# A change to a kernel

A Trainium2 kernel in raw Bass. Each change is traced through the code before it is run; then its result is given, and at the end why.

## The inputs

From the reference program:

~~~python
D_MODEL = 1024
BATCH = 1
SEQ = 512
DEPTH = 1
DEC_BATCH = 8
DEC_SEQ = 4
PAST_LEN = 4096
PAGE_SIZE = 128
N_HEADS_M = 4
HEAD_DIM_M = 256
D_MLSTM = N_HEADS_M * HEAD_DIM_M
MLSTM_CHUNK = 64
POOL_WINDOWS = (2, 4, 8, 16)
N_POOL_GROUPS = 4
POOL_GROUP_DIM = 128
D_POOL = N_POOL_GROUPS * POOL_GROUP_DIM
POOL_BUF = 15
N_EXPERTS = 16
N_EXPERT_GROUPS = 4
EXPERTS_PER_GROUP = N_EXPERTS // N_EXPERT_GROUPS
TOP_K = 2
D_EXPERT = 512
N_IN = 4 * D_MLSTM + 2 * N_HEADS_M + D_POOL + 2 * D_MODEL
ALPHA = (2 * DEPTH) ** 0.25
BETA = (8 * DEPTH) ** -0.25
LN_EPS = 1e-5
kernel_name = "xlstm_pool_moe_hybrid_step"
_drawn_inputs = setup_inputs
def setup_inputs(seed: int = 0) -> dict:
    key = jax.random.key(seed)
    ks = jax.random.split(key, 24)
    nrm = jax.random.normal
    H, dh = N_HEADS_M, HEAD_DIM_M
    forget_bias = jnp.linspace(3.0, 6.0, H)[None, :] + 0.1 * nrm(ks[7], (DEPTH, H))
    input_bias = 0.1 * nrm(ks[8], (DEPTH, H))
    return {
        "x_prompt": nrm(ks[0], (BATCH, SEQ, D_MODEL), jnp.float32),
        "x_sample": nrm(ks[1], (DEC_BATCH, DEC_SEQ, D_MODEL), jnp.float32),
        "state_C": nrm(ks[2], (DEPTH, DEC_BATCH, H, dh, dh), jnp.float32) * dh ** -0.5,
        "state_n": 0.5 * nrm(ks[3], (DEPTH, DEC_BATCH, H, dh), jnp.float32),
        "state_m": 0.5 * nrm(ks[4], (DEPTH, DEC_BATCH, H), jnp.float32),
        "state_pool": nrm(ks[5], (DEPTH, DEC_BATCH, POOL_BUF, D_POOL), jnp.float32),
        "w_in": nrm(ks[6], (DEPTH, D_MODEL, N_IN), jnp.float32) * D_MODEL ** -0.5,
        "b_gate": jnp.concatenate([input_bias, forget_bias], axis=-1).astype(jnp.float32),
        "hn_gain": 1.0 + 0.02 * nrm(ks[9], (DEPTH, H, dh), jnp.float32),
        "w_pool": nrm(ks[10], (DEPTH, N_POOL_GROUPS, POOL_GROUP_DIM, POOL_GROUP_DIM), jnp.float32) * POOL_GROUP_DIM ** -0.5,
        "pool_scale": 1.0 + 0.1 * nrm(ks[11], (DEPTH, D_POOL), jnp.float32),
        "w_proj_a": nrm(ks[12], (DEPTH, D_MLSTM, D_MODEL), jnp.float32) * D_MLSTM ** -0.5,
        "w_proj_b": nrm(ks[13], (DEPTH, D_POOL, D_MODEL), jnp.float32) * D_POOL ** -0.5,
        "w_out": nrm(ks[14], (DEPTH, D_MODEL, D_MODEL), jnp.float32) * (BETA * D_MODEL ** -0.5),
        "ln1_g": 1.0 + 0.02 * nrm(ks[15], (DEPTH, D_MODEL), jnp.float32),
        "ln1_b": 0.02 * nrm(ks[16], (DEPTH, D_MODEL), jnp.float32),
        "ln2_g": 1.0 + 0.02 * nrm(ks[17], (DEPTH, D_MODEL), jnp.float32),
        "ln2_b": 0.02 * nrm(ks[18], (DEPTH, D_MODEL), jnp.float32),
        "w_router": nrm(ks[19], (D_MODEL, N_EXPERTS), jnp.float32) * D_MODEL ** -0.5,
        "b_router": 0.01 * nrm(ks[20], (N_EXPERTS,), jnp.float32),
        "w_e_gate": nrm(ks[21], (DEPTH, N_EXPERTS, D_MODEL, D_EXPERT), jnp.float32) * D_MODEL ** -0.5,
        "w_e_up": nrm(ks[22], (DEPTH, N_EXPERTS, D_MODEL, D_EXPERT), jnp.float32) * D_MODEL ** -0.5,
        "w_e_down": nrm(ks[23], (DEPTH, N_EXPERTS, D_EXPERT, D_MODEL), jnp.float32) * (BETA * D_EXPERT ** -0.5),
    }
def setup_inputs(seed=0):
    import zlib
    import numpy as np
    out = dict(_drawn_inputs(seed))
    spreads = {}
    factors = {}
    for name, (base, spread) in spreads.items():
        noise = np.random.default_rng([zlib.crc32(name.encode()), seed]).standard_normal(out[name].shape)
        drawn = base * np.exp(spread * noise) if base else spread * noise
        out[name] = __import__('jax').numpy.asarray(drawn.astype(out[name].dtype))
    for name, factor in factors.items():
        out[name] = (out[name] * factor).astype(out[name].dtype)
    return out
~~~

## The kernel

This version passes the check below. Parts that the changes do not touch are left out, as marked.

~~~python
from contextlib import ExitStack
import concourse.bass as bass
from concourse import mybir
ALU = mybir.AluOpType
ACT = mybir.ActivationFunctionType
F32 = mybir.dt.float32
F32R = mybir.dt.float32r
BF16 = mybir.dt.bfloat16
I32 = mybir.dt.int32
U32 = mybir.dt.uint32
AX = mybir.AxisListType
P = 128
DM = 1024
SEQ, DB, DT = 512, 8, 4
NS = DB * DT
N = SEQ + NS
PT = SEQ // P
NT = PT + 1
HALF = N // 2
H, DH = 4, 256
# ... lines 21 to 23 left out
VW = DH + 2
# ... lines 25 to 29 left out
ROWS = [P] * PT + [NS]
CONST = {}
def _const_columns():
    at = 0
    for name, width in (("ident", P), ("causal", P), ("causal_s", NS), ("seq_of", DB * NS), ("head_sel", H * P),
# ... lines 35 to 40 left out
C_O, C_U, C_O3, C_GA0, C_PB, C_PA0, C_MIX, C_WO, C_MOE = 12, 15, 17, 18, 20, 22, 23, 32, 36
RAW_SLOTS, SPLIT_SLOTS, MOE_SLOTS, EXPERT_SLOTS = 3, 3, 6, 4
CHUNK = 2048
def _wide_order():
    order = [("X", i) for i in range(NT)] + [("G",)]
    def head(h):
        return [("Q", h, 0), ("Q", h, 1), ("K", h, 0), ("K", h, 1), ("V", h), ("W", h)]
# ... lines 48 to 60 left out
Z = _wide_order()
# ... lines 62 to 66 left out
H_PER_HEAD = 18
S_ROWS = NS // 4
# ... lines 69 to 82 left out
def build(nc, consts, x_prompt, x_sample, state_C, state_n, state_m, state_pool, w_in, b_gate, hn_gain, w_pool,
# ... lines 84 to 126 left out
    sil = keep("sil", [H, NS + DB])
    col = keep("col", [P, 3, NT, H])
    sb40 = keep("sb40", [P, H, NS + DB])
# ... lines 130 to 134 left out
    nn = keep("nn", [NS, DH])
# ... lines 136 to 141 left out
    rsx = keep("rsx", [P, 1])
# ... lines 143 to 163 left out
    XT_END, HT_END = r_xt + 2 * XW * 4, r1
# ... lines 165 to 170 left out
    qt, kt, kw = lay(r1, r1 + 13568, ("qt", [P, 2, N], F32), ("kt", [P, 2, SEQ + P], F32), ("kw", [P, PT, DH], F32))
    ve, kwm, pb, ps_ = lay(r1 + 13568, r_moe, ("ve", [P, NT, VW], F32), ("kwm", [P, 2, DH], F32),
                           ("pb", [P, 1280], F32), ("ps_", [NS, NS], F32))
    bm, smk, qm, cp, cb, hh = lay(r_moe, end, ("bm", [P, H, N], F32), ("smk", [P, H, DB, NS], F32),
                                  ("qm", [P, 2, DB, NS], F32), ("cp", [P, 2, VW], F32),
                                  ("cb", [P, DB, 2, VW], F32), ("hh", [P, NT, DH], F32))
# ... lines 177 to 197 left out
    x1, lng, lnb = lay(r_xt, XT_END, ("x1", [P, NT, DM], F32), ("lng", [P, DM], F32), ("lnb", [P, DM], F32))
# ... lines 199 to 227 left out
    ya, ybk = lay(r_moe, end, ("ya", [P, NT, DM], F32), ("ybk", [P, NT, DM], F32))
    psum = ctx.enter_context(nc.psum_tensor("psum", [P, 8, 512], F32))
    def wide(j):
        return psum[:, 2 * (j % 2):2 * (j % 2) + 2, :]
    def narrow(j):
        return psum[:, 4 + j % 2, :]
    def halves(j):
        return wide(j)[:, :, 0:HALF]
# ... lines 236 to 244 left out
    z_done, t_done, h_done = sem("z_done"), sem("t_done"), sem("h_done")
    z_free = [sem("z_free0"), sem("z_free1")]
# ... lines 247 to 264 left out
    xt_done, xgh_ok, xgl_ok, w_used, sig_ok, hs_ok, hi_done, hth_ok, htl_ok, ya_ok, yd_ok, y_out = (
        sem(n) for n in ("xt_done", "xgh_ok", "xgl_ok", "w_used", "sig_ok", "hs_ok", "hi_done", "hth_ok",
                         "htl_ok", "ya_ok", "yd_ok", "y_out"))
    g_in = [sem("g_in0"), sem("g_in1")]
# ... lines 269 to 272 left out
    fin_ok, v2_ok, r2_ok, c2_ok, n2_ok, g2_ok = (sem(n) for n in ("fin_ok", "v2_ok", "r2_ok", "c2_ok", "n2_ok", "g2_ok"))
    def z_room(eng, j):
        if j >= 2:
            eng.wait_ge(z_free[j % 2], j // 2)
    def z_evacuated(eng, j):
        eng.wait_ge(z_free[j % 2], j // 2 + 1)
# ... lines 279 to 295 left out
    def chunk_end(c):
        if c < C_O:
            return Z[(("Q", c // 3, 1), ("K", c // 3, 1), ("W", c // 3))[c % 3]]
        if c < C_U:
            return Z["O", 2 * (c - C_O) + 1]
        if c < C_O3:
            return Z["U", 2 * (c - C_U) + 1]
# ... lines 303 to 312 left out
    def dense_split_hi(eng, c):
        eng.wait_ge(raw_in[c % RAW_SLOTS], 16 * (c // RAW_SLOTS + 1))
        if c >= SPLIT_SLOTS:
            eng.wait_ge(z_done, chunk_end(c - SPLIT_SLOTS) + 1)
        nc.scalar.copy(split_hi[:, c % SPLIT_SLOTS, :], raw[:, c % RAW_SLOTS, :]).then_inc(w_hi, 1)
    def out_split_hi(eng):
        eng.wait_ge(raw_in[(C_WO + 3) % RAW_SLOTS], 16 * ((C_WO + 3) // RAW_SLOTS + 1))
        eng.wait_ge(w_lo, C_WO + 2)
        nc.scalar.copy(last_hi[:], raw[:, (C_WO + 3) % RAW_SLOTS, :]).then_inc(w_hi, 1)
# ... lines 322 to 326 left out
    def dense_split_lo(eng, c):
        eng.wait_ge(w_hi, c + 1)
        slot = c % SPLIT_SLOTS
        nc.vector.tensor_tensor(split_lo[:, slot, :], raw[:, c % RAW_SLOTS, :], split_hi[:, slot, :].bitcast(F32),
                                ALU.subtract).then_inc(w_lo, 1)
# ... lines 332 to 342 left out
    def _(sp):
# ... lines 344 to 351 left out
        def load_state(h):
            for dt in range(2):
                src = state_C[0][:, h, dt * P:(dt + 1) * P, :].rearrange("b p e -> p b e")
                sp.dma_start(cb[:, :, dt, 0:DH], src).then_inc(c_in, 16)
        def store_prompt_state(h):
            sp.wait_ge(cp_ok, h + 1)
            sp.dma_start(C_prompt[0, 0, h].rearrange("(t p) e -> p t e", p=P), cp[:, :, 0:DH]).then_inc(cp_out, 16)
        def store_sample_state(h):
            sp.wait_ge(c_upd, h + 1)
            for dt in range(2):
                sp.dma_start(C_sample[0][:, h, dt * P:(dt + 1) * P, :].rearrange("b p e -> p b e"),
                             cb[:, :, dt, 0:DH]).then_inc(c_out, 16)
        sp.dma_start(cst[:, 0:P], consts[:, 0:P]).then_inc(id_in, 16)
        for i in range(PT):
            sp.dma_start(xn[:, i, :], x_prompt[0, i * P:(i + 1) * P, :]).then_inc(x_in[i], 16)
        sp.dma_start(xn[0:NS, PT, :], x_sample.rearrange("b t d -> (b t) d")).then_inc(x_in[PT], 16)
# ... lines 368 to 373 left out
        for c in range(3, 6):
            load_chunk(c, win((c % 3) * DM + DH))
        def dense_chunk(c):
            if c < C_O:
                src = win((c % 3) * DM + (c // 3) * DH)
            elif c < C_U:
                src = win(3 * DM + 256 * (c - C_O))
            elif c < C_O3:
                src = win(u0 + 256 * (c - C_U))
# ... lines 383 to 426 left out
        sp.wait_ge(z_done, J_WO)
        sp.wait_ge(y_out, 32)
        for i in range(PT):
            sp.dma_start(x1[:, i, :], x_prompt[0, i * P:(i + 1) * P, :]).then_inc(x1in, 16)
        sp.dma_start(x1[0:NS, PT, :], x_sample.rearrange("b t d -> (b t) d")).then_inc(x1in, 16)
# ... lines 432 to 444 left out
        sp.wait_ge(pool_out, 32)
        for n, (wt, half) in enumerate(((w_e_gate, 0), (w_e_gate, 1), (w_e_up, 0), (w_e_up, 1))):
            expert_chunk(n, None, wt, 0, half)
        for n in range(2):
            expert_chunk(4 + n, None, w_e_gate, 1, n)
        def store_rows():
            for i in range(NT):
                sp.wait_ge(x1_ok, i + 1)
                r = ROWS[i]
                sp.dma_start(x1_rows[i * P:i * P + r, :], x1[0:r, i, :]).then_inc(x1_out, 16)
        store_rows()
        sp.wait_ge(x1_out, 16 * NT)
        sp.dma_start(lng[:], ln2_g[0].partition_broadcast(P)).then_inc(ln_in, 16)
        sp.dma_start(lnb[:], ln2_b[0].partition_broadcast(P)).then_inc(ln_in, 16)
        with sp.Fori(1, NE - 1) as e:
            for j, (wt, half) in enumerate(((w_e_up, 0), (w_e_up, 1), (w_e_down, 0), (w_e_down, 1),
                                            (w_e_gate, 0), (w_e_gate, 1))):
                n = 6 + j
                expert_chunk(n % MOE_SLOTS, 6 * e + (C_MOE + n - 6 + 1 - 6), wt,
                             e if j < 2 else e - 1 if j < 4 else e + 1, half)
        for j, (wt, e, half) in enumerate(((w_e_up, NE - 1, 0), (w_e_up, NE - 1, 1), (w_e_down, NE - 2, 0),
                                           (w_e_down, NE - 2, 1), (w_e_down, NE - 1, 0), (w_e_down, NE - 1, 1))):
            n = 90 + j
            expert_chunk(n % MOE_SLOTS, C_MOE + n - 6 + 1, wt, e, half)
        sp.wait_ge(xa_ok, 1)
        extra = sp.value_load(ctl[0:1, XTRA:XTRA + 1], min_val=0, max_val=XTRA)
        with sp.Fori(0, XTRA) as j:
            with sp.If(extra > j):
# ... lines 473 to 477 left out
        for i in range(NT):
            r = ROWS[i]
            sp.wait_ge(fin_ok, i + 1)
            dst = y_prompt[0, i * P:(i + 1) * P, :] if i < PT else y_sample.rearrange("b t d -> (b t) d")
            sp.dma_start(dst, x1[0:r, i, :]).then_inc(outs, 16)
# ... lines 483 to 489 left out
    def _(pl):
# ... lines 491 to 524 left out
        def gather(e):
            idx = bass.IndirectOffsetOnAxis(ap=idx_i[:, e:e + 1].bitcast(U32), axis=0)
            pl.indirect_dma_start(xg[e % 2][:], None, x1_rows, idx).then_inc(g_in[e % 2], 16)
# ... lines 528 to 536 left out
        for e in range(2, NE):
            if e in OH_FIRST:
                pl.wait_ge(idx_ok, OH_FIRST.index(e) + 1)
            pl.wait_ge(xt_done, e - 1)
# ... lines 541 to 549 left out
        with pl.Fori(0, XTRA) as j:
            with pl.If(extra > j):
# ... lines 552 to 555 left out
                pl.indirect_dma_start(xg[0][:], None, x1_rows, idx).then_inc(g_in[0], 16)
# ... lines 557 to 561 left out
        for i in range(NT):
            r = ROWS[i]
            for a, buf in enumerate((ya, ybk)):
# ... lines 565 to 567 left out
        for i in range(NT + 1):
# ... lines 569 to 573 left out
            if i:
                r = ROWS[i - 1]
                pl.wait_ge(n2_ok, i)
                nc.gpsimd.tensor_tensor(x1[0:r, i - 1, :], x1[0:r, i - 1, :], lng[0:r, :], ALU.mult).then_inc(g2_ok, 1)
    @block.scalar
    def _(ac):
# ... lines 580 to 582 left out
        for i in range(NT):
            r = ROWS[i]
            ac.wait_ge(z_done, Z["X", i] + 1)
            src = wide(Z["X", i]).rearrange("p b (q t) -> p (b q) t", q=4)[:, :, 0:r]
            nc.scalar.copy(x_hi[:, 0:KT * N].rearrange("p (k t) -> p k t", k=KT)[:, :, i * P:i * P + r],
# ... lines 588 to 590 left out
        for q in range(2):
            last = nc.scalar.copy(wg_hi[:, :, 32 * q:32 * q + H], wg_raw[:, :, q * H:(q + 1) * H])
# ... lines 593 to 596 left out
        nc.scalar.activation(g_r[:], m_r[:], ACT.Exp).then_inc(act, 1)
        ac.wait_ge(act, 1)
        nc.scalar.activation(m_r[:], g_r[:], ACT.Ln, bias=1.0).then_inc(gate_l, 1)
        dense_split_hi(ac, 2)
        def query(h, c):
            j = Z["Q", h, c]
            ac.wait_ge(z_done, j + 1)
            nc.scalar.copy(two(qt[:, c, :]), halves(j)).then_inc(z_free[j % 2], 1)
        def key(h, c):
            j = Z["K", h, c]
            ac.wait_ge(z_done, j + 1)
            nc.scalar.activation(two(kt[:, c, 0:N]), halves(j), ACT.Copy, scale=DH ** -0.5)
            nc.scalar.activation(kt[:, c, N:].rearrange("p (g n) -> p g n", g=3),
                                 halves(j)[:, 1, SEQ - HALF:].unsqueeze(1).to_broadcast([P, 3, NS]), ACT.Copy,
                                 scale=DH ** -0.5).then_inc(z_free[j % 2], 1)
        query(0, 0)
        query(0, 1)
        dense_split_hi(ac, 3)
        ac.wait_ge(row_ok, 1)
        nc.scalar.activation(em[:], mt[:], ACT.Exp, scale=-1.0).then_inc(em_ok, 1)
        nc.scalar.activation(w_r[:], w_r[:], ACT.Exp).then_inc(em_ok, 1)
        nc.scalar.activation(sil[:], sil[:], ACT.Exp).then_inc(em_ok, 1)
        ac.wait_ge(em_ok, 3)
        for q, row in enumerate((g_r, em, w_r)):
            last = nc.scalar.copy(rep4[:, q, :].rearrange("p (g n) -> p g n", g=4),
                                  row[:, SEQ:N].unsqueeze(1).to_broadcast([H, 4, NS]))
        last.then_inc(em_ok, 1)
        key(0, 0)
        key(0, 1)
        dense_split_hi(ac, 4)
        for h in range(H):
            j = Z["B", h]
            ac.wait_ge(z_done, j + 1)
            nc.scalar.copy(two(bm[:, h, :]), halves(j)).then_inc(z_free[j % 2], 1)
        dense_split_hi(ac, 5)
        def decay(h):
            ac.wait_ge(diag_ok, h + 1)
            for i in range(PT):
                d = pb[:, PB_AT[i]:PB_AT[i] + P]
                nc.scalar.activation(d, d, ACT.Exp)
                if i < PT - 1:
                    w = SEQ - (i + 1) * P
                    nc.scalar.activation(pb[:, PB_AT[i] + P:PB_AT[i] + P + w], bm[:, h, (i + 1) * P:SEQ], ACT.Exp,
                                         bias=ch[h % 2][:, i:i + 1])
            nc.scalar.activation(ps_[:], ps_[:], ACT.Exp).then_inc(e_ok, 1)
        def heads_out(h):
            for c in range(2):
                j = Z["S", h, c]
                ac.wait_ge(z_done, j + 1)
                dst, scale = ht[:, 2 * h + c, :], ch[h % 2][:, 15 + c:16 + c]
                nc.scalar.activation(dst[:, 0:SEQ], wide(j)[:, 0, :], ACT.Copy, scale=scale)
                mine = wide(j)[:, 1, 0:4 * (NS + S_ROWS)].rearrange("p (g n) -> p g n", g=4)[:, :, 0:S_ROWS]
                nc.scalar.activation(dst[:, SEQ:N].rearrange("p (g n) -> p g n", g=4), mine, ACT.Copy, scale=scale
                                     ).then_inc(z_free[j % 2], 1)
        def prompt_state(h):
            if h:
                ac.wait_ge(cp_out, 16 * h)
            for dt in range(2):
                ac.wait_ge(h_done, H_PER_HEAD * h + dt + 1)
                nc.scalar.copy(cp[:, dt, :], psum[:, state_bank(dt), 0:VW]).then_inc(state_free(dt), 1)
        def gate_sig(ct):
            j, s = Z["O", ct], o_gate[ct]
            ac.wait_ge(z_done, j + 1)
            if ct >= 2:
                ac.wait_ge(gl_ok, ct - 1)
            nc.scalar.activation(two(s[:]), halves(j), ACT.Sigmoid).then_inc(z_free[j % 2], 1)
        def gate_high(ct):
            ac.wait_ge(hg_ok, ct + 1)
            nc.scalar.copy(gh[:, ct, :], o_gate[ct][:]).then_inc(gh_ok, 1)
        for h in range(H - 1):
            if h:
                heads_out(h - 1)
            decay(h)
            ac.wait_ge(t_done, T_HEAD + T_PER_HEAD * h + 7)
            ac.wait_ge(qm_ok, h + 1)
            query(h + 1, 0)
            query(h + 1, 1)
            dense_split_hi(ac, 3 * h + 6)
            prompt_state(h)
            key(h + 1, 0)
            key(h + 1, 1)
            dense_split_hi(ac, 3 * h + 7)
            dense_split_hi(ac, 3 * h + 8)
        h = H - 1
        heads_out(h - 1)
        decay(h)
        gate_sig(0)
        ac.wait_ge(t_done, T_HEAD + T_PER_HEAD * h + 7)
        ac.wait_ge(qm_ok, h + 1)
        gate_sig(1)
        gate_high(0)
        gate_high(1)
        dense_split_hi(ac, C_U)
        prompt_state(h)
        gate_sig(2)
        gate_high(2)
        gate_sig(3)
        gate_high(3)
        dense_split_hi(ac, C_U + 1)
# ... lines 696 to 701 left out
        for g in range(NG):
            j = Z["U", g]
            ac.wait_ge(z_done, j + 1)
            nc.scalar.copy(ext[:, g, BUF:BUF + HALF], wide(j)[:, 0, 0:HALF])
            nc.scalar.copy(ext[:, g, BUF + HALF:BUF + SEQ], wide(j)[:, 1, 0:SEQ - HALF])
            v = ext[:, g, BUF + SEQ:EXT].rearrange("p (b t) -> p b t", b=DB)[:, :, BUF:BUF + DT]
            nc.scalar.copy(v, wide(j)[:, 1, SEQ - HALF:HALF].rearrange("p (b t) -> p b t", b=DB)
                           ).then_inc(z_free[j % 2], 1)
# ... lines 710 to 717 left out
        def mix_sig(t, q):
            j = Z["M", t, q]
            ac.wait_ge(z_done, j + 1)
            nc.scalar.activation(two(sg[q][:]), halves(j), ACT.Sigmoid).then_inc(z_free[j % 2], 1)
        def mix_high(t):
            for c in range(2):
                ac.wait_ge(mix_ok, 2 * t + c + 1)
                nc.scalar.copy(mxh[:, (2 * t + c) * N:(2 * t + c + 1) * N], sg[c][:]).then_inc(mxh_ok, 1)
# ... lines 726 to 733 left out
        for g in range(NG):
            j = Z["P", g]
            ac.wait_ge(z_done, j + 1)
            nc.scalar.activation(two(pbh[:, g, :]), halves(j), ACT.Copy, scale=pscale[:, g:g + 1]).then_inc(pbh_ok, 1)
        for ct in range(KT):
            j = Z["PB", ct]
            ac.wait_ge(z_done, j + 1)
            nc.scalar.copy(two(yb[:, ct, :]), halves(j)).then_inc(z_free[j % 2], 1)
# ... lines 742 to 757 left out
        def expert_hi(n, used_sem, used, in_more=0, slot=None):
# ... lines 759 to 761 left out
            nc.scalar.copy(hi, raw2[:, n % MOE_SLOTS, :]).then_inc(w_hi, 1)
        def evac_x1t(i):
            r, j = ROWS[i], Z["XT", i]
            ac.wait_ge(z_done, j + 1)
            src = wide(j).rearrange("p b (q t) -> p (b q) t", q=4)[:, :, 0:r]
            nc.scalar.copy(x1t[i % 2][:, :, 0:r], src).then_inc(z_free[j % 2], 1)
        for i in range(NT - 1):
            evac_x1t(i)
        for n in range(3):
            expert_hi(n, z_done, Z["T", NT - 1] + 1)
# ... lines 772 to 774 left out
        expert_hi(3, z_done, Z["T", NT - 1] + 1)
        nc.scalar.activation(warm[:], const("ones", 1)[:, 0:1], ACT.Sigmoid)
        ac.wait_ge(x1_out, 16 * NT)
        for i in range(NT):
            r = ROWS[i]
            nc.scalar.mul(x1[0:r, i, :], x1[0:r, i, :], ALPHA).then_inc(xal_ok, 1)
        def split_x(e):
            nc.scalar.copy(xgh[e % 2][:], wide(0).rearrange("p b (q t) -> p (b q) t", q=4)).then_inc(xgh_ok, 1)
        def split_h():
            nc.scalar.copy(hth[:], psum[:, 6, :].rearrange("p (q t) -> p q t", q=4)).then_inc(hth_ok, 1)
        def gate_sigmoid():
            nc.scalar.activation(gs[:], psum[:, 2, :], ACT.Sigmoid).then_inc(sig_ok, 1)
        def store_half(e):
            nc.scalar.copy(ys[e % 2][:, 0:512], psum[:, 4, :]).then_inc(ya_ok, 1)
        ac.wait_ge(xt_done, 1)
        split_x(0)
        expert_hi(4, w_used, 1)
        ac.wait_ge(w_used, 2)
        gate_sigmoid()
        expert_hi(5, w_used, 2)
        expert_hi(6, w_used, 3)
        expert_hi(7, w_used, 4)
        ac.wait_ge(xt_done, 2)
        split_x(1)
        ac.wait_ge(hi_done, 1)
        split_h()
        def turn(e, odd, last=False, y_used=None):
            n0 = 10 if odd else 16
            more = 16 * e - (16 if odd else 32)
            for j in range(6):
                if j == 1:
                    ac.wait_ge(w_used, 6 * e)
                    ac.wait_ge(hs_ok, e)
                    gate_sigmoid()
                if j == 4 and not last:
                    ac.wait_ge(xt_done, e + 2)
                    split_x(0 if odd else 1)
                if j < 4 or not last:
                    expert_hi(n0 - 2 + j, w_used, 6 * e + (j - 1), more)
            ac.wait_ge(w_used, 6 * e + 4)
# ... lines 815 to 825 left out
        ac.wait_ge(w_used, 6 * NE)
        ac.wait_ge(ys_out[1], 16 * (NE // 2 - 1))
        store_half(1)
        extra = ac.value_load(ctl[0:1, XTRA:XTRA + 1], min_val=0, max_val=XTRA)
        with ac.Fori(0, XTRA) as j:
            with ac.If(extra > j):
                ac.wait_ge(xt_done, j + (NE + 1))
                split_x(0)
                for m in range(6):
                    expert_hi(m, w_used, 6 * j + (96 if m < 4 else 93 + m), 16 * j + 256)
                    if m == 3:
                        ac.wait_ge(w_used, 6 * j + 98)
                        gate_sigmoid()
                ac.wait_ge(hi_done, j + (NE + 1))
                split_h()
                ac.wait_ge(w_used, 6 * j + 102)
                store_half(0)
            ac.nop()
        for i in range(NT):
            r = ROWS[i]
            ac.wait_ge(c2_ok, i + 1)
            nc.scalar.activation(x1[0:r, i, :], x1[0:r, i, :], ACT.Identity, scale=hrs[0:r, i:i + 1],
                                 bias=hnm[0:r, i:i + 1]).then_inc(n2_ok, 1)
    @block.vector
    def _(ve_):
        v = nc.vector
        st = Steps(dve)
        def step(ins):
            ve_.wait_ge(dve, st.mark(ins))
        def bc(ap, axis, shape):
            return ap.unsqueeze(axis).to_broadcast(shape)
        v.memset(x_hi[:, KT * N:].bitcast(F32), 0.0)
        v.memset(x_lo[:, KT * N:].bitcast(F32), 0.0)
# ... lines 859 to 861 left out
        for i in range(NT):
# ... lines 863 to 865 left out
            src = wide(j).rearrange("p b (q t) -> p (b q) t", q=4)[:, :, 0:r]
            v.tensor_tensor(dst(x_lo), src, dst(x_hi).bitcast(F32), ALU.subtract).then_inc(z_free[j % 2], 1)
# ... lines 868 to 872 left out
        v.memset(ve[:, :, DH:DH + 1], 1.0)
        v.memset(ve[:, :, DH + 1:VW], 0.0)
        v.memset(cb[:, :, :, DH + 1:VW], 0.0)
        dense_split_lo(ve_, 0)
        ve_.wait_ge(gate_in, 32)
        j = Z["G",]
        ve_.wait_ge(z_done, j + 1)
        two = lambda t: t.rearrange("p (a n) -> p a n", a=2)
        v.tensor_copy(two(li[:]), halves(j)[0:H])
        v.tensor_copy(two(lf[:]), halves(j)[32:32 + H]).then_inc(z_free[j % 2], 1)
# ... lines 883 to 886 left out
        dense_split_lo(ve_, 1)
# ... lines 888 to 907 left out
        v.tensor_tensor(sil[:, 0:NS].rearrange("p (b t) -> p b t", b=DB), mp.to_broadcast([H, DB, DT]), samp(m_r),
                        ALU.subtract)
        v.tensor_tensor(sil[:, NS:NS + DB].unsqueeze(2), mp, m_last, ALU.subtract).then_inc(row_ok, 1)
        dense_split_lo(ve_, 2)
        dense_split_lo(ve_, 3)
# ... lines 913 to 916 left out
        v.tensor_copy(sb40[:].rearrange("p h n -> p (h n)"), narrow(T_SIL)[:, 0:H * (NS + DB)]
                      ).then_inc(t_free[T_SIL % 2], 1)
        ve_.wait_ge(t_done, T_N + 1)
        v.tensor_copy(ntr[:].rearrange("p c b h -> p (c b h)"), narrow(T_N)[:, 0:2 * NS]).then_inc(t_free[T_N % 2], 1)
# ... lines 921 to 924 left out
        for g in range(4):
            last = v.tensor_copy(seq4[g * NS:(g + 1) * NS, :], const("tok_seq", NS)[:, 2 * g:2 * g + 2])
        step(last)
        v.tensor_tensor(wm[:], bc(col[:, 2, PT, :], 2, [P, H, 2]), bc(seq4[:], 1, [P, H, 2]), ALU.mult)
        for h in range(H):
            v.tensor_tensor(smk[:, h], bc(sb40[:, h, 0:NS], 1, [P, DB, NS]),
                            const("seq_of").rearrange("p (b t) -> p b t", b=DB), ALU.mult).then_inc(ready, 1)
        ve_.wait_ge(par_in, 48)
        ve_.wait_ge(ready, H)
        dense_split_lo(ve_, 4)
        def values(h):
            j = Z["V", h]
            ve_.wait_ge(z_done, j + 1)
            v.tensor_copy(ve[:, 0:PT, 0:DH], wide(j).rearrange("p b (q n) -> p (b q) n", q=2)
                          ).then_inc(z_free[j % 2], 1)
            j = Z["W", h]
            ve_.wait_ge(z_done, j + 1)
            for g in range(4):
                last = v.tensor_copy(ve[g * NS:(g + 1) * NS, PT, 0:DH], wide(j)[0:NS, 0, 0:DH])
            last.then_inc(z_free[j % 2], 1)
        values(0)
        def gate_mult(ct):
            z_evacuated(ve_, Z["O", ct])
            z_evacuated(ve_, Z["S", ct // 2, ct % 2])
            s = o_gate[ct]
            v.tensor_tensor(s[:], s[:], ht[:, ct, :], ALU.mult).then_inc(hg_ok, 1)
        def gate_low(ct):
            ve_.wait_ge(gh_ok, ct + 1)
            v.tensor_tensor(gl[:, ct, :], o_gate[ct][:], gh[:, ct, :].bitcast(F32), ALU.subtract).then_inc(gl_ok, 1)
        def decay_start(h):
            c = ch[h % 2]
            z_evacuated(ve_, Z["B", h])
            if h >= 2:
                z_evacuated(ve_, Z["S", h - 2, 1])
            v.tensor_copy(c[:, 0:15], col[:, :, :, h].rearrange("p q i -> p (q i)"))
            v.tensor_copy(c[:, 15:17], gain[:, 2 * h:2 * h + 2])
            step(v.tensor_copy(c[:, 17:25], sb40[:, h, NS:NS + DB]))
            for i in range(PT):
                v.scalar_tensor_tensor(pb[:, PB_AT[i]:PB_AT[i] + P], bm[:, h, i * P:i * P + P], c[:, i:i + 1],
                                       const("causal"), ALU.add, ALU.add)
            v.scalar_tensor_tensor(ps_[:], bm[0:NS, h, SEQ:N], c[0:NS, PT:PT + 1], const("causal_s", NS),
                                   ALU.add, ALU.add).then_inc(diag_ok, 1)
        def keys(h, q):
            j = T_HEAD + T_PER_HEAD * h + q
            ve_.wait_ge(t_done, j + 1)
            for k in range(2):
                i = 2 * q + k
                last = v.tensor_scalar(kw[:, i, :], narrow(j)[:, k * DH:(k + 1) * DH], ch[h % 2][:, 10 + i:11 + i],
                                       None, ALU.mult)
            last.then_inc(t_free[j % 2], 1)
        def sample_queries(h):
            if h:
                ve_.wait_ge(c_upd, h)
            v.tensor_copy(cb[:, :, :, DH:DH + 1].rearrange("p b c o -> p b (c o)"),
# ... lines 979 to 981 left out
            for c in range(2):
                last = v.tensor_tensor(qm[:, c], bc(qt[:, c, SEQ:N], 1, [P, DB, NS]), smk[:, h], ALU.mult)
            last.then_inc(qm_ok, 1)
        def sample_keys(h):
            j = T_HEAD + T_PER_HEAD * h + 2
            ve_.wait_ge(t_done, j + 1)
            v.tensor_tensor(kwm[:], bc(narrow(j)[:, 0:DH], 1, [P, 2, DH]), bc(wm[:, h, :], 2, [P, 2, DH]), ALU.mult)
            ve_.wait_ge(e_ok, h + 1)
            v.tensor_tensor(ps_[:], narrow(j)[0:NS, DH:DH + NS], ps_[:], ALU.mult).then_inc(t_free[j % 2], 1)
# ... lines 991 to 996 left out
        def normalised(h, i):
            j, r = T_HEAD + T_PER_HEAD * h + 7 + i, P
            ve_.wait_ge(t_done, j + 1)
            d = narrow(j)[0:r, DH:DH + 1]
# ... lines 1001 to 1003 left out
            v.tensor_scalar(hh[0:r, i, :], narrow(j)[0:r, 0:DH], den[0:r, 1, i:i + 1], None, ALU.mult
# ... lines 1005 to 1007 left out
        def variance(h):
            h_evac(ve_, h, 1)
            v.tensor_copy(ncols[:, 0:8].rearrange("p (c h) -> p c h", c=2)[:, :, h:h + 1], cp[:, :, DH:DH + 1]
# ... lines 1011 to 1016 left out
        def states(h, first, end_):
            for n in range(first, end_):
                b, c = 2 * ((n - 2) % 4) + (n - 2) // 8, (n - 2) // 4 % 2
                ve_.wait_ge(h_done, H_PER_HEAD * h + n + 1)
                v.scalar_tensor_tensor(cb[:, b, c, :], cb[:, b, c, :], ch[h % 2][:, 17 + b:18 + b],
                                       psum[:, state_bank(n), 0:VW], ALU.mult, ALU.add).then_inc(state_free(n), 1)
# ... lines 1023 to 1027 left out
        def states_end(h):
            h_evac(ve_, h, H_PER_HEAD - 1)
            v.tensor_copy(ncols[:, 8:72].rearrange("p (c b h) -> p b c h", c=2, b=DB)[:, :, :, h:h + 1],
                          cb[:, :, :, DH:DH + 1]).then_inc(c_upd, 1)
        for h in range(H):
            last_head = h == H - 1
            decay_start(h)
            if h == 0:
                dense_split_lo(ve_, 5)
# ... lines 1037 to 1041 left out
            if last_head:
# ... lines 1043 to 1046 left out
            if last_head:
                gate_mult(1)
                gate_low(0)
                gate_low(1)
                dense_split_lo(ve_, C_U)
            else:
                dense_split_lo(ve_, 3 * h + 6)
            normalised(h, 0)
            normalised(h, 1)
            if last_head:
                gate_mult(2)
                gate_low(2)
            normalised(h, 2)
            normalised(h, 3)
            if last_head:
                gate_mult(3)
                gate_low(3)
                dense_split_lo(ve_, C_U + 1)
            else:
                dense_split_lo(ve_, 3 * h + 7)
            normalised(h, 4)
            variance(h)
            states(h, 2, 6)
            norm(h)
            states(h, 6, H_PER_HEAD)
            states_end(h)
            if last_head:
                gate_mult(4)
                gate_mult(5)
                gate_low(4)
                gate_low(5)
                dense_split_lo(ve_, C_O3)
            else:
                values(h + 1)
                dense_split_lo(ve_, 3 * h + 8)
        ve_.wait_ge(gl_ok, 6)
        v.memset(ext[:, :, 0:BUF], 0.0)
        dense_split_lo(ve_, C_GA0)
        ve_.wait_ge(t_done, T_POOL + 1)
        hist = narrow(T_POOL)[:, 0:NG * DB * BUF].rearrange("p (g b t) -> p g b t", g=NG, b=DB)
        seqs = lambda t, g: t[:, g, BUF + SEQ:EXT].rearrange("p (b t) -> p b t", b=DB)
        for g in range(NG):
            last = v.tensor_copy(seqs(ext, g)[:, :, 0:BUF], hist[:, g])
        last.then_inc(t_free[T_POOL % 2], 1)
        dense_split_lo(ve_, C_GA0 + 1)
        t_evacuated(ve_, T_POOL)
        z_evacuated(ve_, Z["U", 2])
        z_evacuated(ve_, Z["U", 3])
        v.tensor_copy(po[:, :, 0:BUF], ext[:, :, SEQ:SEQ + BUF])
# ... lines 1096 to 1100 left out
        ve_.wait_ge(z_done, Z["S", H - 1, 1] + 1)
# ... lines 1102 to 1115 left out
        dense_split_lo(ve_, C_PB)
# ... lines 1117 to 1127 left out
        dense_split_lo(ve_, C_PB + 1)
        dense_split_lo(ve_, C_PA0)
        for g in range(NG):
            j = Z["P", g]
            ve_.wait_ge(pbh_ok, g + 1)
            v.scalar_tensor_tensor(two(pbl[:, g, :]), halves(j), pscale[:, g:g + 1], two(pbh[:, g, :]).bitcast(F32),
                                   ALU.mult, ALU.subtract).then_inc(z_free[j % 2], 1)
        dense_split_lo(ve_, C_MIX)
        dense_split_lo(ve_, C_MIX + 1)
        ve_.wait_ge(z_done, Z["PB", KT - 1] + 1)
        v.memset(mxh[:, KT * N:].bitcast(F32), 0.0)
        v.memset(mxl[:, KT * N:].bitcast(F32), 0.0)
        def mix(t):
            for c in range(2):
                j = Z["M", t, 4 + c]
                s = sg[c]
                ve_.wait_ge(z_done, j + 1)
                z_evacuated(ve_, Z["M", t, c])
                v.tensor_tensor(two(s[:]), halves(j), two(s[:]), ALU.mult).then_inc(z_free[j % 2], 1)
# ... lines 1147 to 1154 left out
        dense_split_lo(ve_, C_MIX + 2)
        for t in range(1, 4):
            dense_split_lo(ve_, C_MIX + 3 * t)
            dense_split_lo(ve_, C_MIX + 3 * t + 1)
            mix(t)
            dense_split_lo(ve_, C_MIX + 3 * t + 2)
# ... lines 1161 to 1165 left out
        v.tensor_copy(before_b[:], const("before"))
# ... lines 1167 to 1170 left out
        for a, (r, t) in enumerate(((P, slice(0, PT)), (NS, slice(PT, NT)))):
            j = J_WO + a
            ve_.wait_ge(z_done, j + 1)
            src = wide(j).rearrange("p b (q n) -> p (b q) n", q=2)[0:r, 0:t.stop - t.start, :]
            v.scalar_tensor_tensor(x1[0:r, t, 0:256], x1[0:r, t, 0:256], ALPHA, src, ALU.mult, ALU.add
                                   ).then_inc(z_free[j % 2], 1)
        def row_stats(i, var_sem):
            r = ROWS[i]
            for q in range(2):
                last = v.bn_stats(lst[0:r, i, q, :], x1[0:r, i, 512 * q:512 * q + 512])
# ... lines 1181 to 1188 left out
        def row_bias(i, in_sem, out_sem):
            r = ROWS[i]
            ve_.wait_ge(in_sem, i + 1)
            v.tensor_tensor(x1[0:r, i, :], x1[0:r, i, :], lnb[0:r, :], ALU.add).then_inc(out_sem, 1)
        step(v.memset(lg[:], 0.0))
        ve_.wait_ge(ln_in, 32)
        for i in range(NT):
            r, j = ROWS[i], Z["T", i]
            ve_.wait_ge(z_done, j + 1)
            v.scalar_tensor_tensor(x1[0:r, i, 256:DM], x1[0:r, i, 256:DM], ALPHA,
                                   wide(j).rearrange("p b n -> p (b n)")[0:r, 0:DM - 256], ALU.mult, ALU.add
                                   ).then_inc(z_free[j % 2], 1)
# ... lines 1201 to 1204 left out
            step(v.scalar_tensor_tensor(x1[0:r, i, :], x1[0:r, i, :], hmv[0:r, i, 0:1], lng[0:r, :], ALU.subtract,
                                        ALU.mult))
            ve_.wait_ge(lr_ok, i + 1)
            v.scalar_tensor_tensor(x1[0:r, i, :], x1[0:r, i, :], hrs[0:r, i:i + 1], lnb[0:r, :], ALU.mult, ALU.add
# ... lines 1209 to 1212 left out
        v.tensor_tensor(lg[:, 0:PT, :], logits[:, 0:PT, :], bc(brt[:], 1, [P, PT, NE]), ALU.add)
        v.tensor_tensor(lg[0:NS, PT, :], logits[0:NS, PT, :], brt[0:NS, :], ALU.add).then_inc(t_free[T_LOGIT % 2], 1)
# ... lines 1215 to 1302 left out
        def x_low(e):
            v.tensor_tensor(xgl[e % 2][:], wide(0).rearrange("p b (q t) -> p (b q) t", q=4),
                            xgh[e % 2][:].bitcast(F32), ALU.subtract).then_inc(xgl_ok, 1)
        def silu(done):
            ve_.wait_ge(sig_ok, done + 1)
            ve_.wait_ge(dve, st.mark(v.tensor_tensor(gs[:], psum[:, 2, :], gs[:], ALU.mult)))
        def times_up():
            v.tensor_tensor(hs[:], psum[:, 3, :], gs[:], ALU.mult).then_inc(hs_ok, 1)
        def h_low():
            v.tensor_tensor(htl[:], psum[:, 6, :].rearrange("p (q t) -> p q t", q=4), hth[:].bitcast(F32),
                            ALU.subtract).then_inc(htl_ok, 1)
        def store_half(e):
            v.tensor_copy(ys[e % 2][:, 512:DM], psum[:, 5, :]).then_inc(yd_ok, 1)
        ve_.wait_ge(xgh_ok, 1)
        x_low(0)
        moe_split_lo(4, C_MOE + 5)
        silu(0)
        moe_split_lo(5, C_MOE + 6)
        moe_split_lo(6, C_MOE + 7)
        moe_split_lo(7, C_MOE + 8)
        ve_.wait_ge(w_used, 4)
        times_up()
        ve_.wait_ge(xgh_ok, 2)
        x_low(1)
        ve_.wait_ge(hth_ok, 1)
        h_low()
        slots_of(1)
        def turn(e, odd, last=False, y_used=None):
            n0 = 8 if odd else 14
            for j in range(6):
                if j == 4:
                    ve_.wait_ge(w_used, 6 * e + 2)
                    times_up()
                    if not last:
                        ve_.wait_ge(xgh_ok, e + 2)
                        x_low(0 if odd else 1)
                if j < 4 or not last:
                    moe_split_lo(n0 + j, 6 * e + (C_MOE + 3 + j))
                if j == 1:
                    silu(e)
            ve_.wait_ge(w_used, 6 * e + 4)
# ... lines 1344 to 1360 left out
        ve_.wait_ge(w_used, 6 * NE)
# ... lines 1362 to 1364 left out
        with ve_.Fori(0, XTRA) as j:
            st.loop(j, 5)
            with ve_.If(extra > j):
                bx = rsx[:, 0:1]
# ... lines 1369 to 1379 left out
                ve_.wait_ge(xgh_ok, j + (NE + 1))
                x_low(0)
                for m in range(6):
                    moe_split_lo(m, 6 * j + (C_MOE + 97 + m))
                    if m == 3:
                        silu(j + NE)
                        ve_.wait_ge(w_used, 6 * j + 100)
                        times_up()
                        ve_.wait_ge(hth_ok, j + (NE + 1))
                        h_low()
                ve_.wait_ge(w_used, 6 * j + 102)
# ... lines 1391 to 1393 left out
        def combine(i):
# ... lines 1395 to 1397 left out
            step2(v.scalar_tensor_tensor(x1[0:r, i, :], ya[0:r, i, :], gates_ab[0:r, 0, i:i + 1], x1[0:r, i, :],
                                         ALU.mult, ALU.add))
            step2(v.scalar_tensor_tensor(x1[0:r, i, :], ybk[0:r, i, :], gates_ab[0:r, 1, i:i + 1], x1[0:r, i, :],
# ... lines 1401 to 1406 left out
        for i in range(NT + 2):
            if i < NT:
                combine(i)
                r = ROWS[i]
                for q in range(2):
                    last = v.bn_stats(lst[0:r, i, q, :], x1[0:r, i, 512 * q:512 * q + 512])
# ... lines 1413 to 1417 left out
            if i >= 2:
                row_bias(i - 2, g2_ok, fin_ok)
    @block.tensor
    def _(pe):
# ... lines 1422 to 1430 left out
        for i in range(NT):
# ... lines 1432 to 1434 left out
            out = wide(j).rearrange("p b (q t) -> p (b q) t", q=4)
            for k in range(KT):
                last = nc.tensor.transpose(out[:, k, 0:r], xn[0:r, i, whole(k)], ident[0:r, 0:r])
            last.then_inc(z_done, 1)
# ... lines 1439 to 1447 left out
        last.then_inc(z_done, 1)
        def half(j, a, c, col_, rhs_hi, rhs_lo, kk=KT, ks=None):
# ... lines 1450 to 1456 left out
            if a == 1 and (ks is None or ks[-1] == kk - 1):
                last.then_inc(z_done, 1)
# ... lines 1459 to 1461 left out
        def value_part(h, part, parts):
            pairs = [(i, k) for i in range(NT) for k in range(KT)]
            n = len(pairs) // parts
            for i, k in pairs[part * n:part * n + n]:
                j = Z["V", h] if i < PT else Z["W", h]
                if k == 0 and i % PT == 0:
                    z_room(pe, j)
                    pe.wait_ge(w_lo, 3 * h + 3)
                out = wide(j).rearrange("p b (q n) -> p (b q) n", q=2)[:, i % PT, :]
                w_h, w_l = chunk(3 * h + 2, k, 0, DH)
                last = product3(out, xcols(x_hi, k, i * P, P), xcols(x_lo, k, i * P, P), w_h, w_l, k == 0, k == KT - 1)
                if k == KT - 1 and i >= PT - 1:
                    last.then_inc(z_done, 1)
# ... lines 1475 to 1482 left out
        for q, row in enumerate((g_r, em, w_r)):
            for i in range(NT):
                at = (q * NT + i) * H
                src = row[:, i * P:i * P + P] if i < PT else rep4[:, q, :]
# ... lines 1487 to 1489 left out
        for h in range(H):
            at = h * (NS + DB)
            last = mm(narrow(T_SIL)[:, at:at + NS + DB], head_sel[:, whole(h)], sil[:], start=True, stop=True)
# ... lines 1493 to 1495 left out
        for c in range(2):
            last = nc.tensor.transpose(narrow(T_N)[:, c * NS:c * NS + NS], nn[:, whole(c)], ident[0:NS, 0:NS])
        last.then_inc(t_done, 1)
        value_part(0, 0, 1)
        for h in range(H):
# ... lines 1501 to 1505 left out
            last.then_inc(z_done, 1)
        def heads_in(h):
            pe.wait_ge(hn_ok, h + 1)
            for c in range(2):
                j = Z["S", h, c]
                z_room(pe, j)
                for i in range(NT):
                    out = wide(j)[:, i // PT, i % PT * P:i % PT * P + P]
                    last = nc.tensor.transpose(out, hh[:, i, whole(c)], ident)
                last.then_inc(z_done, 1)
        def keys_in(h, q):
            j = T_HEAD + T_PER_HEAD * h + q
            t_room(pe, j)
            if h and q < 2:
                h_evac(pe, h - 1, H_PER_HEAD - 1 - (j % 2 == 0))
            for i in range(2 * q, min(2 * q + 2, NT)):
                for c in range(2):
                    at = (i % 2) * DH + c * P
                    last = nc.tensor.transpose(narrow(j)[:, at:at + P], kt[:, c, i * P:i * P + P], ident)
            if q == 2:
                for c in range(2):
                    last = mm(narrow(j)[0:NS, DH:DH + NS], kt[:, c, SEQ:N], qt[:, c, SEQ:N], start=c == 0,
# ... lines 1528 to 1536 left out
        def prompt_state_in(h):
            z_evacuated(pe, Z["V", h])
            t_evacuated(pe, T_HEAD + T_PER_HEAD * h + 1)
            for c in range(2):
                h_room(pe, h, c)
                for i in range(PT):
                    last = mm(psum[:, state_bank(c), 0:VW], kw[:, i, whole(c)], ve[:, i, :], start=i == 0, stop=i == PT - 1)
                last.then_inc(h_done, 1)
        def rows_out(h, t):
# ... lines 1546 to 1548 left out
            for i in range(t + 1):
                at = PB_AT[i] + (t - i) * P
                last = mm(narrow(j)[:, 0:VW], pb[:, at:at + P], ve[:, i, :], start=i == 0, stop=i == t)
            last.then_inc(t_done, 1)
        def sample_rows_out(h):
# ... lines 1554 to 1558 left out
            z_evacuated(pe, Z["W", h])
            for g in range(4):
                mm(narrow(j)[g * NS:(g + 1) * NS, 0:VW], ps_[:], ve[0:NS, PT, :], start=True, stop=False)
            for q in range(4):
                b, c = q // 2, q % 2
                for g in range(4):
                    last = mm(narrow(j)[g * NS:(g + 1) * NS, 0:VW], qm[:, c, 2 * g + b, :], cb[:, 2 * g + b, c, :],
                              start=False, stop=q == 3)
            last.then_inc(t_done, 1)
        def sample_state_in(h, u):
# ... lines 1569 to 1572 left out
            for g in range(4):
                n = 2 + 4 * u + g
                h_room(pe, h, n)
                rows = slice(g * NS, (g + 1) * NS)
                mm(psum[:, state_bank(n), 0:VW], kwm[rows, b, whole(c)], ve[rows, PT, :], start=True, stop=True
# ... lines 1578 to 1620 left out
        for g in range(NG):
            project(Z["U", g], C_U + g // 2, (g % 2) * P, x_hi, x_lo)
# ... lines 1623 to 1644 left out
        for g in range(NG):
# ... lines 1646 to 1650 left out
            last.then_inc(z_done, 1)
# ... lines 1652 to 1669 left out
        for i in range(NT):
            j = J_WO + i // PT
            if i % PT == 0:
                z_room(pe, j)
            last = out_rows(i, 0, wide(j).rearrange("p b (q n) -> p (b q) n", q=2)[:, i % PT, :])
            if i >= PT - 1:
                last.then_inc(z_done, 1)
        def rest_of_rows(i):
            j = Z["T", i]
            z_room(pe, j)
            for q in range(1, 4):
                pe.wait_ge(w_lo, C_WO + q + 1)
                last = out_rows(i, q, wide(j).rearrange("p b (q n) -> p (b q) n", q=2)[:, q - 1, :])
            last.then_inc(z_done, 1)
        def x1_columns(i):
# ... lines 1685 to 1687 left out
            out = wide(j).rearrange("p b (q t) -> p (b q) t", q=4)
            for k in range(KT):
                last = nc.tensor.transpose(out[:, k, 0:r], x1[0:r, i, whole(k)], ident[0:r, 0:r])
            last.then_inc(z_done, 1)
# ... lines 1692 to 1726 left out
        def rows_in(e):
            out = wide(0).rearrange("p b (q t) -> p (b q) t", q=4)
            cols = xg[e % 2][:].rearrange("t (p k) -> t k p", k=KT)
            for k in range(KT):
                last = nc.tensor.transpose(out[:, k, :], cols[:, k, :], ident)
            last.then_inc(xt_done, 1)
        def up(e, n, bank, half):
# ... lines 1734 to 1739 left out
            last.then_inc(w_used, 1)
        def down(n, half):
# ... lines 1742 to 1746 left out
                    last = product3(psum[:, 4 + a, :], hth[:, kk, :], htl[:, kk, :], hi[:, at], lo[:, at], kk == 0,
                                    kk == 3)
            last.then_inc(w_used, 1)
        def hidden_in():
            cols = hs[:].rearrange("t (p k) -> t k p", k=4)
            for k in range(4):
                last = nc.tensor.transpose(psum[:, 6, k * P:(k + 1) * P], cols[:, k, :], ident)
            last.then_inc(hi_done, 1)
        pe.wait_ge(g_in[0], 16)
        rows_in(0)
        pe.wait_ge(xgl_ok, 1)
        for n in range(4):
            pe.wait_ge(w_lo, C_MOE + n + 1)
            up(0, n, 2 + n // 2, n % 2)
        pe.wait_ge(g_in[1], 16)
        rows_in(1)
        pe.wait_ge(hs_ok, 1)
        hidden_in()
        def turn(e, odd, n0, next_rows, first=False):
            pe.wait_ge(xgl_ok, e + 1)
            for j in range(4):
                pe.wait_ge(w_lo, 6 * e + (C_MOE + j - 1))
                up(1 if odd else 0, n0 + j, 2 + j // 2, j % 2)
            if next_rows is not None:
                pe.wait_ge(*next_rows)
                rows_in(0 if odd else 1)
            pe.wait_ge(htl_ok, e)
            if not first:
                pe.wait_ge(yd_ok, e - 1)
                pe.wait_ge(ya_ok, e - 1)
# ... lines 1777 to 1781 left out
        turn(1, True, 4, (g_in[0], 32), first=True)
        rows_of(1)
        turn(2, False, 10, (g_in[1], 32))
        rows_of(2)
        turn(3, True, 16, (g_in[0], 48))
        with pe.Fori(2, NE // 2 - 1) as t:
            turn(2 * t, False, 10, (g_in[1], 16 * t + 16))
            turn(2 * t + 1, True, 16, (g_in[0], 16 * t + 32))
        turn(NE - 2, False, 10, (g_in[1], 16 * (NE // 2)))
# ... lines 1791 to 1798 left out
        with pe.Fori(0, XTRA) as j:
            with pe.If(extra > j):
# ... lines 1801 to 1806 left out
                pe.wait_ge(g_in[0], 16 * j + 16 * (NE // 2 + 1))
                rows_in(0)
# ... lines 1809 to 1824 left out
_OUTS = [(1, SEQ, DM), (DB, DT, DM), (1, 1, H, DH, DH), (1, 1, H, DH), (1, 1, H), (1, 1, BUF, NG * GD),
         (1, DB, H, DH, DH), (1, DB, H, DH), (1, DB, H), (1, DB, BUF, NG * GD)]
def _constants():
# ... lines 1828 to 1833 left out
    s = np.arange(NS)[None, :]
# ... lines 1835 to 1837 left out
    put("seq_of", (np.arange(DB)[:, None] == np.arange(NS)[None, :] // DT).reshape(1, -1))
# ... lines 1839 to 1866 left out
~~~

## The check

Each version is built for the chip and then run in the instruction-level simulator with its race detector on. The run must end, and the outputs must be finite and agree with the reference within bounds. A version can fail by a data race, a semaphore race, a deadlock, NaN or inf, wrong values, a read of memory that it has not written, or a refusal by the build. The simulator fills memory that was never written with NaN and refuses most reads of bytes that still belong to an earlier tile. The race detector takes semaphore waits and drains, with what follows from them, as order. Queue order serves between TensorE's matmuls and transposes, except in the row-tile case below; on another engine it does not order a compute instruction's write after an earlier compute instruction's read, whatever the distance. It also counts as data races, when nothing orders them, two engines on one PSUM bank and 32-partition quadrant, reads included; two matmuls from different row tiles of one tiling mode into one bank and quadrant; and two Pool instructions in which different Q7 cores both read or both write the same 16 partitions, the cores being counted from each operand's start partition. A wait on an engine's compute instruction covers its earlier compute instructions. Most reads of SBUF or PSUM bytes last written under another tensor's name are refused, padding included.

## Change 1, to the kernel above

~~~diff
--- before.py
+++ after.py
@@ -841,6 +841,8 @@
                 ac.wait_ge(w_used, 6 * j + 102)
                 store_half(0)
             ac.nop()
+        ac.wait_ge(fin_ok, 0+1)
+        nc.scalar.activation(ya[:, 0, :], x1[:, 0, :], ACT.Copy, accum_out=rsx[:])
         for i in range(NT):
             r = ROWS[i]
             ac.wait_ge(c2_ok, i + 1)
~~~

### Trace

1. The diff has one hunk, on the ScalarE queue, between `ac.nop()` at the end of the extra-expert loop and the final `for i in range(NT)` loop. It adds `ac.wait_ge(fin_ok, 0+1)` and an ACTIVATE Copy that reads `x1[:, 0, :]`, writes `ya[:, 0, :]` and puts its accumulator output into `rsx[:]`. Buffers: `x1`, `ya`, `rsx` ([P, 1]). Semaphore: `fin_ok`, awaited at 1. No PSUM bank is touched.

2. Who raises `fin_ok`? The printed user is VectorE: `row_bias(i - 2, g2_ok, fin_ok)`, under `if i >= 2` in `for i in range(NT + 2)`. Inside, `ve_.wait_ge(in_sem, i + 1)` precedes `v.tensor_tensor(x1[0:r, i, :], x1[0:r, i, :], lnb[0:r, :], ALU.add).then_inc(out_sem, 1)`. For row block 0, that add waits on `g2_ok >= 1` and then raises `fin_ok` to 1.

3. Who raises `g2_ok`? GpSimd, in `for i in range(NT + 1)`: for i = 1 it runs `pl.wait_ge(n2_ok, i)`, that is `n2_ok >= 1`, then `nc.gpsimd.tensor_tensor(x1[0:r, i - 1, :], ...).then_inc(g2_ok, 1)`. The first increment of `g2_ok` therefore needs `n2_ok >= 1`.

4. Who raises `n2_ok`? The ScalarE loop directly below the insertion: `ac.wait_ge(c2_ok, i + 1)` and `nc.scalar.activation(x1[0:r, i, :], x1[0:r, i, :], ACT.Identity, scale=hrs..., bias=hnm...).then_inc(n2_ok, 1)`. Its i = 0 trip stands behind the new wait on the same queue.

5. Does the queue let the i = 0 normalisation pass the new wait? The wait is an instruction of the ScalarE stream. The Trainium skill's PSUM page states that ScalarE's queue is strict FIFO, and nothing after the wait is reached until it is met. With `fin_ok` at 0 the chain is: ScalarE waits `fin_ok >= 1`; VectorE waits `g2_ok >= 1` before that increment; GpSimd waits `n2_ok >= 1`; ScalarE would raise `n2_ok` only after the wait. The four links form a ring.

6. Could `fin_ok` already be 1 from elsewhere? It is created with `v2_ok, r2_ok, c2_ok, n2_ok, g2_ok` for this tail. The printed uses are the SP wait `sp.wait_ge(fin_ok, i + 1)` before the output stores, and the VectorE `row_bias` call. The first layer norm uses `lr_ok` and other names in its printed lines. If an earlier increment existed, SP's wait for block 0 would release the store of `x1[0:r, 0, :]` before its final add, so the passing version's use of the count gives one increment per finished block. An earlier increment of `n2_ok` would similarly release the GpSimd multiply before its normalised input, and one of `g2_ok` the VectorE add before that multiply. The left-out lines between 1395 and 1417 stand in and around VectorE's `combine` and its tail loop, and lines 569 to 573 are GpSimd work inside its own tail loop; the printed waits in both places remain required.

7. First trips by hand. VectorE i = 0: `combine(0)`, `bn_stats` on block 0. VectorE i = 1: the same for block 1. VectorE i = 2: `combine(2)`, statistics, then `row_bias(0)`, waiting on `g2_ok >= 1`. GpSimd i = 1 sits at `n2_ok >= 1`. SP sits at `fin_ok >= 1` for i = 0. ScalarE sits at the new wait. No middle or last trip is reached: blocks 1 to 4 would need ScalarE trips i = 1 to 4, also behind the wait.

8. Would the new instruction be legal and ordered otherwise? `ya` is [P, NT, DM] F32 and `x1` has the same shape, so block 0 is 128 by 1024 on both sides. `rsx` is a kept [P, 1] tensor and fits one accumulator value per partition. Copy with no bias is used elsewhere as `ACT.Copy`. The printed operands give no reason for a refusal.

9. Would the write to `ya` race? `combine(0)` reads `ya[0:r, 0, :]` on VectorE before its block 0 add, and a wait on an engine's compute instruction covers its earlier compute instructions, so `fin_ok >= 1` would order that read. `rsx` is read in VectorE's extra loop as `bx = rsx[:, 0:1]`, also earlier in that queue. SP's store and this activation both only read `x1` block 0. These places close, but only if the wait is ever met.

10. Does a race or refusal come ahead of the stall? Everything before the inserted wait is unchanged, and the activation never issues. The ring of steps 2 to 5 holds on every schedule, since it rests on semaphore counts and queue position alone. The forecast is a deadlock: the run stops in the tail with ScalarE, VectorE, GpSimd and SP all waiting, whether the build or the simulator reports it.

Verdict before the run: it deadlocks (chance of passing: 2 in 100).

### Result

The version deadlocked.

~~~text
DeadlockException: Deadlock detected!
simulate(): machine quiescent with 18 timeline(s) still parked — deadlock:
  core 0 I-1472: parked on SemWait { wait: SyncWait { sync_type: semaphore, id: 217, ant_name: Some("fin_ok"), wait_mode: sem_ge_imm, wait_value: Some(1), wait_reg: None }, receive_overhead_ns: 8 }
  core 0 I-2985: parked on SemWait { wait: SyncWait { sync_type: semaphore, id: 222, ant_name: Some("g2_ok"), wait_mode: sem_ge_imm, wait_value: Some(1), wait_reg: None }, receive_overhead_ns: 7 }
  core 0 I-480: parked on SemWait { wait: SyncWait { sync_type: semaphore, id: 217, ant_name: Some("fin_ok"), wait_mode: sem_ge_imm, wait_value: Some(1), wait_reg: None }, receive_overhead_ns: 0 }
  core 0 I-754: parked on SemWait { wait: SyncWait { sync_type: semaphore, id: 221, ant_name: Some("n2_ok"), wait_mode: sem_ge_imm, wait_value: Some(1), wait_reg: None }, receive_overhead_ns: 35 }
[cut]
~~~

## Trying a fix

Step 5's ring is confirmed: I-2985 waits on `g2_ok` at 1, I-754 on `n2_ok` at 1, I-1472 and I-480 on `fin_ok` at 1; the rest is cut. The repair moves the added pair behind ScalarE's last `n2_ok` increment.

~~~diff
--- before.py
+++ after.py
@@ -842,6 +842,4 @@
                 store_half(0)
             ac.nop()
-        ac.wait_ge(fin_ok, 0+1)
-        nc.scalar.activation(ya[:, 0, :], x1[:, 0, :], ACT.Copy, accum_out=rsx[:])
         for i in range(NT):
             r = ROWS[i]
@@ -849,4 +847,6 @@
             nc.scalar.activation(x1[0:r, i, :], x1[0:r, i, :], ACT.Identity, scale=hrs[0:r, i:i + 1],
                                  bias=hnm[0:r, i:i + 1]).then_inc(n2_ok, 1)
+        ac.wait_ge(fin_ok, 0+1)
+        nc.scalar.activation(ya[:, 0, :], x1[:, 0, :], ACT.Copy, accum_out=rsx[:])
     @block.vector
     def _(ve_):
~~~

ScalarE now raises `n2_ok` for every block before it waits, so GpSimd and VectorE can reach `fin_ok` 1. That count orders the copy after `combine(0)`'s read of `ya` and after VectorE's use of `rsx`; the store of `x1` only reads. The risk left is that the activation now issues for the first time, with an accumulator output and with buffers whose other uses may lie in left-out lines. A pass is likely. Chance of passing: 91 in 100.

The patched version passed the check.

The run confirms that moving the pair behind the loop ends the deadlock, and it is the first run in which the added activation issues; the patched version was not run on a chip. The patch cures the fault and keeps the whole change. It gives up only the place ahead of the normalisation, where the wait could never be met. The forecast's word on `rsx` rests on uses in left-out lines.

## Why change 1 failed

The rule that decides the case comes from the code: a wait cannot be met when it stands on its engine's queue ahead of an increment that the awaited count depends on. Before the change, ScalarE's final loop waited only on `c2_ok` ahead of each `n2_ok` increment. The Trainium skill's page on debugging hangs lists an unsatisfiable set of semaphore waits as a cause of hangs, so a chip would hang too (not run).

The trace in hindsight. The trace's forecast was right. Steps 2 to 5 decided it, and they hold. Step 6 rested partly on left-out lines when it ruled out an earlier increment, inferring from how the passing code uses the counts; the message settles that doubt, with all three semaphores still awaited at 1. Steps 8 and 9 concern an instruction that the failing run never reached. The patched version issues it and passes, which agrees with both, though step 9 took the order of `rsx` from a printed binding whose uses are left out.

To carry over. When a wait is added on an engine ahead of existing work, follow the awaited semaphore back through each engine that feeds it, and check that no increment which the awaited count needs stands later on the waiting engine's own stream.
